# A change to a kernel

A Trainium2 kernel in Tile. Each change is traced through the code before it is run; then its result is given, and at the end why.

## The inputs

From the reference program:

~~~python
D_MODEL = 2048
BATCH = 1
SEQ = 256
DEPTH = 2
D_MIX = D_MODEL
DIFF_WIDTH = D_MIX // 2
DIFF_HEAD_DIM = 128
DIFF_V_DIM = 2 * DIFF_HEAD_DIM
DIFF_HEADS = DIFF_WIDTH // DIFF_V_DIM
MLA_V = 128
MLA_HEADS = (D_MIX - DIFF_WIDTH) // MLA_V
MLA_NOPE = 128
MLA_ROPE = 64
Q_LORA = D_MODEL // 4
KV_LORA = D_MODEL // 8
D_FF = 4 * D_MODEL
NUM_BUCKETS = 32
MAX_DISTANCE = 128
ROPE_THETA = 10000.0
Q_BLOCK = 128
EPS = 1e-6
DIFF_Q_COLS = DIFF_HEADS * 2 * DIFF_HEAD_DIM
DIFF_K_COLS = DIFF_HEADS * 2 * DIFF_HEAD_DIM
DIFF_V_COLS = DIFF_HEADS * DIFF_V_DIM
OFF_DQ = 0
OFF_DK = OFF_DQ + DIFF_Q_COLS
OFF_DV = OFF_DK + DIFF_K_COLS
OFF_CQ = OFF_DV + DIFF_V_COLS
OFF_CKV = OFF_CQ + Q_LORA
OFF_KR = OFF_CKV + KV_LORA
IN_COLS = OFF_KR + MLA_ROPE
kernel_name = "hybrid_diffattn_mla_encoder"
_drawn_inputs = setup_inputs
def setup_inputs(seed: int = 0) -> dict:
    key = jax.random.key(seed)
    ks = jax.random.split(key, 24)
    f32 = jnp.float32
    def nrm(k, shape, scale):
        return jax.random.normal(k, shape, f32) * scale
    x = jax.random.normal(ks[0], (BATCH, SEQ, D_MODEL), f32)
    c = jax.random.normal(ks[1], (BATCH, D_MODEL), f32)
    offset = jax.random.randint(ks[2], (BATCH,), 0, 1024, dtype=jnp.int32)
    positions = (offset[:, None] + jnp.arange(SEQ, dtype=jnp.int32)[None, :]).astype(jnp.int32)
    return {
        "x": x,
        "c": c,
        "positions": positions,
        "rel_bias_table": nrm(ks[3], (NUM_BUCKETS, DIFF_HEADS), 0.5),
        "w_ada": nrm(ks[4], (DEPTH, D_MODEL, 6 * D_MODEL), D_MODEL ** -0.5),
        "b_ada": nrm(ks[5], (DEPTH, 6 * D_MODEL), 0.02),
        "w_in": nrm(ks[6], (DEPTH, D_MODEL, IN_COLS), D_MODEL ** -0.5),
        "diff_lambda_q1": nrm(ks[7], (DEPTH, DIFF_HEAD_DIM), 0.1),
        "diff_lambda_k1": nrm(ks[8], (DEPTH, DIFF_HEAD_DIM), 0.1),
        "diff_lambda_q2": nrm(ks[9], (DEPTH, DIFF_HEAD_DIM), 0.1),
        "diff_lambda_k2": nrm(ks[10], (DEPTH, DIFF_HEAD_DIM), 0.1),
        "diff_subln_g": 1.0 + nrm(ks[11], (DEPTH, DIFF_V_DIM), 0.02),
        "q_norm_g": 1.0 + nrm(ks[12], (DEPTH, Q_LORA), 0.02),
        "w_uq": nrm(ks[13], (DEPTH, Q_LORA, MLA_HEADS * (MLA_NOPE + MLA_ROPE)), Q_LORA ** -0.5),
        "kv_norm_g": 1.0 + nrm(ks[14], (DEPTH, KV_LORA), 0.02),
        "w_ukv": nrm(ks[15], (DEPTH, KV_LORA, MLA_HEADS * (MLA_NOPE + MLA_V)), KV_LORA ** -0.5),
        "w_o": nrm(ks[16], (DEPTH, D_MIX, D_MODEL), D_MIX ** -0.5),
        "w_mlp_in": nrm(ks[17], (DEPTH, D_MODEL, D_FF), D_MODEL ** -0.5),
        "w_mlp_out": nrm(ks[18], (DEPTH, D_FF, D_MODEL), D_FF ** -0.5),
        "final_norm_g": 1.0 + nrm(ks[19], (D_MODEL,), 0.02),
    }
def setup_inputs(seed=0):
    import zlib
    import numpy as np
    out = dict(_drawn_inputs(seed))
    spreads = {}
    factors = {'diff_lambda_k1': 8.0,
     'diff_lambda_q2': 4.538,
     'diff_subln_g': 7.15,
     'q_norm_g': 8.0,
     'kv_norm_g': 8.0,
     'final_norm_g': 2.942}
    for name, (base, spread) in spreads.items():
        noise = np.random.default_rng([zlib.crc32(name.encode()), seed]).standard_normal(out[name].shape)
        drawn = base * np.exp(spread * noise) if base else spread * noise
        out[name] = __import__('jax').numpy.asarray(drawn.astype(out[name].dtype))
    for name, factor in factors.items():
        out[name] = (out[name] * factor).astype(out[name].dtype)
    return out
~~~

## The kernel

This version passes the check below. Parts that the changes do not touch are left out, as marked.

~~~python
import math
from contextlib import ExitStack, nullcontext
from types import SimpleNamespace
import numpy as np
import concourse.bass as bass
from concourse import mybir
from concourse.masks import make_identity
F32 = mybir.dt.float32
F32R = mybir.dt.float32r
I32 = mybir.dt.int32
AF = mybir.ActivationFunctionType
ALU = mybir.AluOpType
AX = mybir.AxisListType
P = 128
T = 256
TX = T + 2
D = 2048
NK = D // P
DEPTH = 2
HD = 4
HM = 8
DFF = 8192
NFB = DFF // D
EPS = 1e-6
INV_D = 1.0 / D
BUCKET_FROM = [0, 1, 2, 3, 4, 5, 6, 7, 8, 12, 16, 23, 32, 46, 64, 91, 129]
INV_FREQ = [
# ... lines 28 to 36 left out
C_DELTA = 0
C_PERM = 32
C_CB = 160
C_W2 = 168
C_FREQ = 176
C_SGN = 177
NCONST = 178
V_BADA = 0
V_SUBLN = 192
V_QG = 196
V_KVG = 204
V_LAM = 208
V_T = 216
V_C = 248
NVEC = 264
def two_pi_parts():
    parts, rest = [], 2.0 * math.pi
    for _ in range(6):
        e = math.floor(math.log2(rest))
        q = 2.0 ** (e - 5)
        part = math.floor(rest / q) * q
        parts.append(part)
        rest -= part
    parts.append(rest)
    return parts
# ... lines 62 to 81 left out
EARLY = {4: (0,), 5: (1,), 6: (2,)}
WHOLE = 6
NAHEAD = 6
NNORM = 12
LATE = 2
TURNED = 0, 0, 2
RATE_A0, RATE_Q, RATE_A3, RATE_O, RATE_A1, RATE_A2, RATE_K, RATE_M, RATE_V = 0.7, 2.7, 1.7, 0.75, 0.5, 0.7, 0.6, 0.68, 1.15
FILL = "0|1|2|3|e|l||r"
class Trunk:
    def __init__(self, ctx, tc, io):
        self.nc, self.tc, self.io = tc.nc, tc, io
        pool = lambda name, bufs, **k: ctx.enter_context(tc.tile_pool(name=name, bufs=bufs, **k))
        self.fp = pool("fp", 1)
        self.wp = pool("wp", 4)
        self.up = pool("up", 40)
# ... lines 97 to 107 left out
    def name(self, s):
        self.n += 1
        return f"{s}_{self.n}"
    def u(self, name, dt=F32):
        return self.up.tile([P, 2, T], dt, tag="u", name=self.name(name))
    def t(self, name, dt=F32):
        return self.tp.tile([P, 2, T], dt, tag="t", name=self.name(name))
    def s(self, name, n=2):
        return self.sp.tile([P, n], F32, tag=f"s{n}", name=self.name(name))
    def bank(self, name):
        return self.pp.tile([P, 2, T], F32, tag="b", name=self.name(name))
    def weights(self, src, width=2048, after=None, first=0):
        nc = self.nc
        raw = self.raw(src, width)
        out = []
        half = width // 2
        for i in range(2):
            v = raw[:, i * half : (i + 1) * half]
            hi = self.wp.tile([P, half], F32R, tag="hi", name=self.name("hi"), bufs=4)
            lo = self.wp.tile([P, half], F32R, tag="lo", name=self.name("lo"), bufs=4)
# ... lines 128 to 134 left out
        self.lo = ins
# ... lines 136 to 141 left out
    def raw(self, src, width):
        raw = self.wp.tile([P, width], F32, tag="raw", name=self.name("raw"), bufs=5)
        self.nc.sync.dma_start(raw, src)
        return raw
    def parts(self, name):
        v = self.u(name, F32R)
        return v[:, 0], v[:, 1], v.rearrange("p a b -> p (a b)")
    def split(self, val, name, wide=False):
        if not wide:
            hi, lo = self.u(name + "h", F32R), self.u(name + "l", F32R)
            self.nc.scalar.activation(hi, val, AF.Copy)
            self.nc.vector.tensor_tensor(lo, val, hi.bitcast(F32), ALU.subtract)
            return [(hi[:, i], lo[:, i]) for i in range(2)]
        out = [self.parts(name) for _ in range(2)]
        for i, (hi, lo, _) in enumerate(out):
            self.nc.scalar.activation(hi, val[:, i], AF.Copy)
            self.nc.vector.tensor_tensor(lo, val[:, i], hi.bitcast(F32), ALU.subtract)
        return out
    def mac(self, ps, w, c, m, x, first, last, shared=False):
        mm = self.nc.tensor.matmul
        hi, lo = w[0][:, c : c + m], w[1][:, c : c + m]
        mm(ps, hi, x[0], start=first, stop=False, skip_group_check=shared)
        mm(ps, hi, x[1], start=False, stop=False, skip_group_check=shared)
        mm(ps, lo, x[0], start=False, stop=last, skip_group_check=shared)
    def tile_cols(self, ps, src, xs, m=P):
        nk = len(xs)
        w = self.weights(src, nk * m)
        per = nk // 2
        for k in range(nk):
            self.mac(ps, w[k // per], (k % per) * m, m, xs[k], k == 0, k == nk - 1)
# ... lines 172 to 180 left out
        part = lambda w, i, k: w[k // per][i][:, (k % per) * P : (k % per) * P + P]
        for ps, w in zip(pss, ws):
            for k, (_, _, both) in enumerate(xs):
                mm(ps.rearrange("p a b -> p (a b)"), part(w, 0, k), both, start=k == 0, stop=False)
        for ps, w in zip(pss, ws):
# ... lines 186 to 188 left out
    def open_banks(self, n):
        return [self.bank("pk") for _ in range(n)]
    def by_k(self, banks, srcs, xs, k0, nk, n=4, whole=None, after=None):
        kpb = srcs[0].shape[-1] // (n * P)
        for b, src in enumerate(srcs):
            width = kpb * n * P
            if whole:
                w = [self.wp.tile([P, n * P], F32, tag=tag, name=self.name("w"), bufs=4) for tag in ("hi", "lo")]
# ... lines 197 to 214 left out
    def tokens_by_k(self, pss, w, xs, first, last):
        mm = self.nc.tensor.matmul
        for k, (x, (hi, lo)) in enumerate(zip(xs, w)):
            for t in range(2):
                xh, xl = (v[:, t * P : (t + 1) * P] for v in x[:2])
                ps = pss[t].rearrange("p a b -> p (a b)")
                mm(ps, xh, hi, start=first and k == 0, stop=False)
                mm(ps, xh, lo, start=False, stop=False)
                mm(ps, xl, hi, start=False, stop=last and k == len(xs) - 1)
    def small(self, src, xs, n):
        w = self.weights(src)
        nk = len(xs)
        per = nk // 2
        for j in range(n):
            if j % 2 == 0:
                ps = self.bank("pss")
            for k in range(nk):
                self.mac(ps[:, j % 2], w[k // per], (k % per) * n * P + j * P, P, xs[k], k == 0, k == nk - 1)
            if j % 2:
                yield ps
    def copy(self, ps, name, scale=1.0):
        t = self.u(name)
        self.copied = self.nc.scalar.activation(t, ps, AF.Copy, scale=scale)
        return t
    def ada_plan(self):
        self.mod, self.macc = {}, {}
        for l in range(DEPTH):
            for g in range(6):
                self.mod[l, g] = self.cp.tile([P, NK], F32, name=f"mod{l}{g}")
                self.macc[l, g] = (self.cp if l else self.fp).tile([P, NK], F32, name=f"macc{l}{g}")
        for l in range(DEPTH):
            for gs in ((0, 1), (2,), (3, 4), (5,)):
                self.ada_todo += [(l, g, 2 * q + i) for q in range(8) for g in gs for i in range(2)]
        self.ada_todo.remove(TURNED)
    def ada_load(self):
        w = self.wp.tile([P, D], F32, tag="raw", name=self.name("ada"), bufs=5)
        l, g, i = self.ada_todo.pop(0)
        self.nc.sync.dma_start(w, self.io["w_ada"][l, NK * g + i])
        self.ada_here.append((w, l, g, i))
    def ada_sums(self, after=None):
# ... lines 255 to 273 left out
    def ada(self, n, after=None):
        self.ada_sums(after)
        for _ in range(n):
            self.ada_load()
            self.ada_sums(after)
    def turned_sum(self):
        w = self.raw(self.io["w_adat"], D)
        out = self.bank("pf")[:, 0, :P]
        for k in range(NK):
            c = self.ccol[:, k : k + 1].broadcast_to([P, P])
            self.nc.tensor.matmul(out, w[:, k * P : (k + 1) * P], c, start=k == 0, stop=k == NK - 1)
        return out
    def ada_need(self, l, g, i, after=None):
        most = self.most
        if (l, g, i) in self.ada_todo + [x[1:] for x in self.ada_here]:
            self.most = None
        if (l, g, i) in self.ada_todo:
            self.ada(self.ada_todo.index((l, g, i)) + 1, after)
        if any(x[1:] == (l, g, i) for x in self.ada_here):
            self.ada_sums()
        self.most = most
    def setup(self):
        nc, io, cp = self.nc, self.io, self.cp
        self.ada_plan()
        self.cond = cp.tile([P, D], F32, name="cond")
        row = self.wp.tile([1, D], F32, tag="raw", name="c_row", bufs=5)
        nc.sync.dma_start(row, io["c"])
        tab = cp.tile([P, T + 8 + NCONST + NVEC], F32, name="tab")
# ... lines 302 to 305 left out
        self.x = cp.tile([P, NK, T], F32, name="x")
# ... lines 307 to 309 left out
        for n in (D, 2 * P):
            self.mean[n] = cp.tile([P, P], F32, name=f"mean{n}")
            nc.gpsimd.memset(self.mean[n], 1.0 / n)
        self.eps = cp.tile([P, 1], F32, name="eps")
        nc.gpsimd.memset(self.eps, EPS)
        self.ident = cp.tile([P, P], F32, name="ident")
        make_identity(nc, self.ident)
        self.ccol = cp.tile([P, NK], F32, name="ccol")
# ... lines 318 to 329 left out
        ps = self.bank("pn")[:, 0]
# ... lines 331 to 337 left out
        r = self.cp.tile([P, T], F32, tag="rstd", name="rstd", bufs=2)
        nc.scalar.activation(r, ps, AF.Sqrt, bias=self.eps)
        return r
    def fills(self):
        m = {"l": self.lambdas, "r": self.rope_setup, "e": lambda: self.bias_out(self.last)}
        m.update({str(a): lambda a=a: self.bias_part(a) for a in range(4)})
        return [(lambda w=w: [m[c]() for c in w]) for w in FILL.split("|")]
    def lambdas(self):
# ... lines 346 to 349 left out
        ps = self.bank("pl")[:, 0, :4]
        nc.tensor.matmul(ps, self.mean[D], v[:, :4], start=True, stop=True)
        nc.scalar.activation(e, ps, AF.Exp, scale=float(D))
        self.lam = self.cp.tile([P, 2], F32, name="lam")
        self.gl = self.cp.tile([P, 2, 2], F32, name="gl")
# ... lines 355 to 363 left out
    def bias_setup(self):
        nc, K, pos = self.nc, self.K, self.pos
        n = T + 8
        half = lambda s, dt=F32: self.up.tile([P, 2 * T], dt, tag="u", name=self.name(s))
# ... lines 368 to 382 left out
        self.bias = self.cp.tile([P, HD, 2, T], F32, tag="bias", name="bias", bufs=1)
        self.bt = fh, fl, lh, ll
    def distances(self, a):
# ... lines 386 to 388 left out
        for t in range(2):
            j = 2 * a + t
            d = self.tp.tile([P, T], F32, tag="t", name=self.name("rt"))
# ... lines 392 to 397 left out
    def bias_part(self, a):
        nc, K = self.nc, self.K
        lh, ll = self.bt[2:]
        half = lambda s, dt=F32: self.up.tile([P, 2 * T], dt, tag="u", name=self.name(s))
        r = self.rel.pop(a)
        ps = self.bank("pb")
# ... lines 404 to 428 left out
    def bias_out(self, after):
        if self.evict is None:
            return
        a, ps = self.evict
        self.evict = None
        for h in range(HD):
            ins = self.nc.scalar.activation(
                self.bias[32 * a : 32 * a + 32, h], ps[32 * h : 32 * h + 32], AF.Copy, scale=-1.0
            )
            self.follow(ins, after)
    def follow(self, ins, after):
        self.tc.add_manual_dep(
            ins.ins, after.ins.name,
            mybir.DependencyInfo(mybir.DependencyClass.NoSync, mybir.DependencyReason.DATA),
            reason="issue order",
        )
    def rope_setup(self):
        nc, K, pos = self.nc, self.K, self.pos
        tl = lambda s: self.tp.tile([P, T], F32, tag="t", name=self.name(s))
# ... lines 448 to 454 left out
        for part in two_pi_parts():
# ... lines 456 to 459 left out
        self.cos = self.cp.tile([P, T], F32, name="cos")
        self.sin = self.cp.tile([P, T], F32, name="sin")
# ... lines 462 to 468 left out
    def sumsq(self, acc, val, alone=False, scale=1.0):
        nc = self.nc
        if alone:
            for i in range(2):
                t = self.tp.tile([P, T], F32, tag="t", name=self.name("sqa"))
# ... lines 474 to 481 left out
        nc.scalar.activation(t, val, AF.Square, scale=scale)
        nc.vector.tensor_tensor(acc[2], acc[2], t, ALU.add)
        return acc
    def rstd(self, acc, n):
        ps, r = self.total(acc, n)
        return self.spread(ps, r), ps[:, 1]
    def total(self, acc, n):
        ps = self.bank("pn")
        acc = acc[:2] + acc[3:]
        for i, a in enumerate(acc):
            self.sums(ps, a, n, i == 0, i == len(acc) - 1)
        return self.root(ps)
    def sums(self, ps, a, n, first, last):
        for t in range(2):
            self.nc.tensor.matmul(
                ps[:, 0, t * P : (t + 1) * P], a[:, t * P : (t + 1) * P], self.mean[n],
                start=first and t == 0, stop=last, skip_group_check=True,
            )
    def root(self, ps):
        nc = self.nc
        r = self.s("root")
        nc.scalar.activation(r, ps[:, 0].rearrange("p (a b) -> p a b", b=P)[:, :, 0], AF.Sqrt, bias=self.eps)
        self.inverse = nc.vector.reciprocal(r, r)
        return ps, r
    def spread(self, ps, r):
        for t in range(2):
            self.nc.tensor.transpose(
                ps[:, 1, t * P : (t + 1) * P], r[:, t : t + 1].broadcast_to([P, P]), self.ident
            )
        out = self.cp.tile([P, T], F32, tag="rstd", name=self.name("rstd"), bufs=2)
        self.nc.scalar.activation(out, ps[:, 1], AF.Copy)
        return out
    def ahead(self, l, sh, sc, src):
        return SimpleNamespace(l=l, sh=sh, sc=sc, src=src, parts=[], banks=None, r=None, ready=0, steps=0)
    def ahead_fill(self, st, ready=0):
        st.ready += ready
        while len(st.parts) < min(st.ready, 2 * st.steps + 6):
            self.ahead_part(st, len(st.parts))
    def ahead_part(self, st, k):
# ... lines 521 to 524 left out
        hi, lo = (self.ap.tile([P, 2, TX], F32R, tag="a", name=self.name(s)) for s in ("ah", "al"))
# ... lines 526 to 533 left out
    def ahead_step(self, st, p):
        if st.banks is None:
            st.banks = [self.bank("pa").rearrange("p a b -> p (a b)") for _ in range(NAHEAD)]
        for i, w in enumerate(self.weights(st.src[p], 2 * NAHEAD * P)):
            k = 2 * p + i
            for j, ps in enumerate(st.banks):
                self.mac(ps[:, :TX], w, j * P, P, st.parts[k], k == 0, k == NK - 1)
        st.steps += 1
        self.ahead_fill(st)
    def ahead_rest(self, st, first, acc, after, loads=0):
# ... lines 544 to 558 left out
    def scaled(self, st, b, out):
        nc = self.nc
        c = self.s("ac")
        for i in range(2):
            ps = st.banks[b + i]
            nc.scalar.activation(c[:, i : i + 1], ps[:, T : T + 1], AF.Copy)
            nc.vector.tensor_tensor(out[:, i], ps[:, :T], st.r, ALU.mult)
        return out, c
    def modulated(self, r, k, sh, sc, whole=None, after=None):
# ... lines 568 to 570 left out
        for i, (hi, lo, _) in enumerate(out):
# ... lines 572 to 575 left out
            nc.scalar.activation(hi, t[:, i], AF.Identity, bias=sh[:, c])
            nc.vector.scalar_tensor_tensor(lo, t[:, i], sh[:, c], hi.bitcast(F32), ALU.add, ALU.subtract)
        if whole is not None:
            f = self.u("hf")
# ... lines 580 to 584 left out
    def latent(self, vals):
        acc = None
        for v in vals:
            acc = self.sumsq(acc, v, scale=2.0 if len(vals) == 2 else 1.0)
        return vals, self.total(acc, D if len(vals) == 2 else 2 * P)
    def latent_rest(self, st, g):
        nc = self.nc
        vals, r = st[0], self.spread(*st[1])
        out = []
        for b, v in enumerate(vals):
            t = self.t("lt")
            for i in range(2):
                k = 2 * b + i
                nc.vector.scalar_tensor_tensor(t[:, i], v[:, i], g[:, k : k + 1], r, ALU.mult, ALU.mult)
            out += self.split(t, "lat")
        return out
    def norm_then_by_k(self, l, acc, sh, sc, src, n, nwhole, fill=(), early=()):
# ... lines 602 to 604 left out
        for p in range(8):
# ... lines 606 to 616 left out
            if p == 0 and not sh:
                tl, tg, ti = TURNED
                self.follow(
                    self.nc.scalar.activation(self.macc[tl, tg][:, ti : ti + 1], turned[:, :1], AF.Copy), self.last
                )
            if p == 5 and not sh:
# ... lines 623 to 640 left out
    def layer(self, l, acc, st):
        nc, io = self.nc, self.io
        qs = 1.0 / math.sqrt(128.0)
        ms = 1.0 / math.sqrt(192.0)
        later = []
        def next_by_k(kqs):
            def f(h):
                if not later:
                    later.extend(self.open_banks(2))
                for kq in kqs:
                    self.by_k(later, [io["w_d"][l, kq]], h, 4 * kq, NK)
            return f
        if l == 0:
            early = {p: next_by_k(kqs) for p, kqs in EARLY.items()}
            h, banks = self.norm_then_by_k(l, acc, 0, 1, io["w_a"], 3, WHOLE, self.fills(), early)
            done = sum(len(k) for k in EARLY.values())
            cqr = [self.copy(ps, "cqr") for ps in banks[:2]]
            ckr = self.copy(banks[2], "ckr")
        else:
            h = acc
            lat = []
            for b in range(0, NAHEAD, 2):
                t, c = self.scaled(st, b, self.u("cr"))
                for i in range(2):
                    nc.scalar.activation(t[:, i], t[:, i], AF.Identity, bias=c[:, i : i + 1])
                lat.append(t)
            cqr, ckr = lat[:2], lat[2]
        self.rate = RATE_A0 if l == 0 else RATE_A1
        q = []
        cq, ckv = [], []
        kk, qn, kn, qr, vm, a, at, v, o = [], [], [], [], [], [], [], [], []
        self.mo = []
        def keys():
            ps = self.bank("pkr")
            self.tile_cols(ps[:, 0], io["w_kr"][l], h)
            self.kr = self.rope_k(ps[:, 0], l)
        def col(i, out, scale):
            def f():
                if i % 2 == 0:
                    self.ps = self.bank("ps")
                self.tile_cols(self.ps[:, i % 2], io["w_t"][l, i], h)
                if i % 2:
                    out.append(self.copy(self.ps, "k", scale))
            return f
        def up_k():
            kn.extend(self.copy(ps, "kn") for ps in self.small(io["w_uk"][l], ckv, 8))
        def up_q(b):
            qn.extend(self.copy(ps, "qn", ms) for ps in self.small(io["w_uq"][l, b], cq, 4))
        def up_r():
            if l:
                qr.extend([self.rope_parts(ps, ms) for ps in self.small(io["w_uq"][l, 2], cq, 4)])
                return
            raw = [self.copy(ps, "qr", ms) for ps in self.small(io["w_uq"][l, 2], cq, 4)]
            self.spun = self.copied
            qr.extend(self.rope_q(x) for x in raw)
        def up_v():
            w = self.weights(io["w_uv"][l], after=None if l else self.spun)
            for cg in range(2):
                pss = [self.bank("pv") for _ in range(2)]
                self.tokens_by_k(pss, [[z[:, 512 * cg : 512 * cg + 512] for z in y] for y in w], ckv, True, True)
                if l:
                    vm.append([self.both(ps, self.vml[:, 2 * cg + t]) for t, ps in enumerate(pss)])
                else:
                    vm.append([self.copy(ps, "vm") for ps in pss])
        def val(cg, kq):
            def f():
                if kq == 0:
                    self.pv = [self.bank("pv") for _ in range(2)]
                w = self.weights(io["w_dv"][l, cg, kq])
                w = [[z[:, 512 * j : 512 * j + 512] for z in y] for y in w for j in range(2)]
                self.tokens_by_k(self.pv, w, h[4 * kq : 4 * kq + 4], kq == 0, kq == 3)
                if kq == 3:
                    v.append([self.copy(ps, "v").rearrange("p a b -> p (a b)") for ps in self.pv])
            return f
        def probs(hd):
            return lambda: a.append(self.diff_probs(l, self.diff_scores(hd, q[hd], kk[hd])))
        def turn(hd):
            return lambda: at.append(self.transposed(a[hd]))
        av = [self.diff_steps(l, hd, at, v, o) for hd in range(HD)]
        heads = [self.mla_steps(l, hm, qn, qr, kn, vm) for hm in range(HM)]
        mla = []
        for i in range(HM + 2):
            for s in range(3):
                if 0 <= i - s < HM:
                    mla.append(heads[i - s][s])
        gkv = self.vec[:, V_KVG + 2 * l : V_KVG + 2 * l + 2]
        gq = self.vec[:, V_QG + 4 * l : V_QG + 4 * l + 4]
        if l == 0:
            next_by_k(range(done, 4))(h)
            q += [self.copy(ps, "q", qs) for ps in banks[3:]]
            lv = self.latent([ckr])
            kk.append(self.copy(later[0], "k", -1.0))
            q.append(self.copy(later[1], "q", qs))
            keys()
            ckv += self.latent_rest(lv, gkv)
            order = [(0, kk, -1.0), (2, kk, -1.0), (4, kk, -1.0)]
            for n, (i, dst, scale) in enumerate(order):
# ... lines 738 to 742 left out
                if n == 0:
                    cq += self.latent_rest(lq, gq)
                a.append(self.diff_probs(l, got, self.copied if n == 2 else None))
        else:
            def two(i, dst, scale):
                ps = self.wides([io["w_q"][0, i + j] for j in range(2)], h)
                dst.append(self.joined(ps, self.u("qk"), scale))
# ... lines 750 to 752 left out
            for hd in range(1, HD):
                two(2 * hd, q, qs)
                if hd == 1:
                    ckv += self.latent_rest(lv, gkv)
                if hd == 2:
                    cq += self.latent_rest(lq, gq)
                probs(hd - 1)()
                two(8 + 2 * hd, kk, -1.0)
                if hd == 1:
                    lq = self.latent(cqr)
            keys()
            self.rate = 0.0
        up_k()
        probs(3)()
        if l:
            self.vml = self.cp.tile([P, HD, 2, T], F32R, tag="bias", name="vml", bufs=1)
        rate = self.rate
        self.rate = 0.0 if l else RATE_Q
        up_q(0)
        self.rate = 0.0 if l else rate
        turn(0)()
        up_r()
        turn(1)()
        if l == 0:
            mla[0]()
            self.rate = RATE_A3
        up_v()
        if l:
            mla[0]()
        turn(2)()
        for f in mla[1 : 2 if l else 3]:
            f()
        up_q(1)
        if l:
            self.rate = RATE_V
            mla[2]()
        turn(3)()
        for f in mla[3:6]:
            f()
        self.interleave(
            [val(cg, kq) for cg in range(2) for kq in range(4)],
            mla[6:] + [av[0][0], av[1][0]],
        )
        acc = None
        g = self.mod[l, 2]
        if l:
            self.rate = RATE_A2
        self.ada_need(l, 2, NK - 1)
        if l == 0:
            self.rate = RATE_O
        banks = self.open_banks(2)
        self.by_k(banks, [io["w_oa"][l, 0]], self.mo, 0, NK)
        for f in (av[0][1], av[1][1], av[2][0], av[3][0]):
            f()
        self.by_k(banks, [io["w_oa"][l, 1]], self.mo, 4, NK)
        av[2][1]()
        av[3][1]()
        o = self.mo + o
        for kq in (2, 3):
            self.by_k(banks, [io["w_oa"][l, kq]], o, 4 * kq, NK)
# ... lines 813 to 816 left out
        with self.tc.manual_schedule(engines={mybir.EngineType.PE}) if l else nullcontext():
# ... lines 818 to 837 left out
            if st:
                h = self.ahead_rest(st, 0, acc, 2, 5)
                first = NAHEAD, lambda: [self.relu2(*self.scaled(st, b, self.t("sum"))) for b in range(0, NAHEAD, 2)]
            else:
                h, banks = self.norm_then_by_k(l, acc, 3, 4, io["w_n0"], 3, 0)
                high = self.high
                first = NNORM, lambda: [
                    self.relu2(b, after=a) for b, a in zip(banks, [high, *self.highs, *self.highs[1:] * 3])
                ]
# ... lines 847 to 849 left out
    def mlp(self, l, h, first, g):
        io = self.io
# ... lines 852 to 855 left out
        held = []
        for fb in range(NFB):
# ... lines 858 to 870 left out
            for cols in ((0, 1), (2,), (3,)) if last else ((0, 1), (2, 3)):
# ... lines 872 to 894 left out
                for c, ps in zip(cols, pss):
                    for t in range(2):
                        flat = ps[t].rearrange("p a b -> p (a b)")
                        if end:
                            self.before = self.end_tile(y[t][c], flat, c, t)
                        elif fb == 0:
                            y[t][c] = self.u("y").rearrange("p a b -> p (a b)")
                            self.nc.scalar.activation(y[t][c], flat, AF.Copy)
                        else:
                            self.nc.vector.tensor_tensor(y[t][c], flat, y[t][c], ALU.add)
        if nxt:
            acc = self.turned(3, y, g, acc, nxt)
            return self.ahead_rest(nxt, 1, acc, 2, 7), nxt
        return y, None
    def end_plan(self, y, g):
        nc = self.nc
        flat = lambda z: z.rearrange("p a b -> p (a b)")
        self.gb, self.fgb = [], []
        self.part = self.cp.tile([P, 4, 2], F32, name="part")
        def rows_of(c):
            def f():
                ps = flat(self.bank("gt"))
                for j in range(4):
                    k = 4 * c + j
                    nc.tensor.transpose(
                        ps[:, j * P : (j + 1) * P], g[:, k : k + 1].broadcast_to([P, P]), self.ident
                    )
                self.gb.append(self.flat_copy(ps, "gb"))
                self.fgb.append(flat(self.u("fgb")))
                nc.sync.dma_start(self.fgb[c], self.io["fg"][:, 512 * c : 512 * c + 512])
            return f
        def turn(c):
            def f():
                for t in range(2):
                    ps = flat(self.bank("xt"))
                    for j in range(4):
                        nc.tensor.transpose(
                            ps[:, j * P : (j + 1) * P], self.x[:, 4 * c + j, t * P : (t + 1) * P], self.ident
                        )
                    nc.vector.tensor_tensor(y[t][c], y[t][c], self.gb[c], ALU.mult)
                    nc.vector.tensor_tensor(y[t][c], ps, y[t][c], ALU.add)
            return f
        both = lambda *fs: lambda: [f() for f in fs]
        return [both(rows_of(0), rows_of(1)), both(rows_of(2), rows_of(3))] + [turn(c) for c in range(4)]
    def flat_copy(self, ps, name):
        t = self.u(name).rearrange("p a b -> p (a b)")
        self.nc.scalar.activation(t, ps, AF.Copy)
        return t
    def end_tile(self, z, ps, c, t):
        nc = self.nc
        flat = lambda v: v.rearrange("p a b -> p (a b)")
# ... lines 946 to 958 left out
        if c == 3:
            r = self.s("rt", 1)
            nc.scalar.activation(r, self.part[:, 3, t : t + 1], AF.Sqrt, bias=self.some[:, t : t + 1], scale=INV_D)
            nc.vector.reciprocal(r, r)
            self.rt.append(r)
        return last
    def end(self, y):
        nc = self.nc
        for t, order, act in ((0, (0, 1, 3, 2), (0, 1)), (1, (0, 2, 1, 3), (2,))):
            r = self.rt[t]
            for c in order:
                z = self.y3 if c == 3 and t == 0 else y[t][c]
                if c in act:
                    nc.scalar.activation(z, z, AF.Copy, scale=r)
                elif c == 3 and t:
                    nc.vector.scalar_tensor_tensor(z, z, r, self.fgb[c], ALU.mult, ALU.mult)
# ... lines 975 to 979 left out
                q.dma_start(self.io["out"][t * P : (t + 1) * P, 512 * c : 512 * c + 512], z)
    def rows(self, pss, w, xs, first, last, apart=False):
        n = len(pss)
        per = len(xs) // 2
        steps = [(k, (t,)) for t in range(2) for k in range(len(xs))] if apart else [(k, (0, 1)) for k in range(len(xs))]
        for k, ts in steps:
# ... lines 986 to 989 left out
            for t in ts:
                tok = slice(t * P, (t + 1) * P)
                out = [ps[t].rearrange("p a b -> p (a b)") for ps in pss]
                part = [slice(512 * j, 512 * j + 512) for j in range(n)]
                mm = self.nc.tensor.matmul
                for j, o in enumerate(out):
                    mm(o, xh[:, tok], hi[:, part[j]], start=start, stop=False)
                for j, o in enumerate(out):
                    mm(o, xh[:, tok], lo[:, part[j]], start=False, stop=False)
                for j, o in enumerate(out):
                    mm(o, xl[:, tok], hi[:, part[j]], start=False, stop=stop)
    def turned(self, c, y, g, acc, nxt=None, last=False):
        for m in range(4 * c, 4 * c + 4, 2):
            ps = self.bank("yt")
            for i in range(2):
                for t in range(2):
                    f = (m + i - 4 * c) * P
                    self.nc.tensor.transpose(ps[:, i, t * P : (t + 1) * P], y[t][c][:, f : f + P], self.ident)
            self.update(m, ps, g)
            acc = self.sumsq(acc, self.x[:, m : m + 2], last and m == NK - 2)
            if nxt:
                self.ahead_fill(nxt, 2)
        return acc
    def interleave(self, heavy, light):
        n, done = len(heavy), 0
        for i, f in enumerate(heavy):
            f()
            upto = (i + 1) * len(light) // n
            for g in light[done:upto]:
                g()
            done = upto
    def update(self, m, ps, g):
        for i in range(2):
            x = self.x[:, m + i]
            p = ps[i] if isinstance(ps, list) else ps[:, i]
            self.nc.vector.scalar_tensor_tensor(x, p, g[:, m + i : m + i + 1], x, ALU.mult, ALU.add)
    def joined(self, ps, out, scale=1.0):
        for i in range(2):
            t = out[:, i]
            self.nc.scalar.activation(t, ps[i][:, 0], AF.Copy, scale=scale)
            if scale == 1.0:
                self.nc.vector.tensor_tensor(t, ps[i][:, 1], t, ALU.add)
            else:
                self.nc.vector.scalar_tensor_tensor(t, ps[i][:, 1], scale, t, ALU.mult, ALU.add)
        return out
    def relu2(self, ps, bias=None, after=None):
        r = self.t("relu")
        if bias is None:
            ins = self.nc.scalar.activation(r, ps, AF.Relu)
            if after is not None:
                self.follow(ins, after)
        else:
            for i in range(2):
                self.nc.scalar.activation(r[:, i], ps[:, i], AF.Relu, bias=bias[:, i : i + 1])
        self.nc.scalar.activation(r, r, AF.Square)
        return self.split(r, "hid", True)
    def rope_k(self, ps, l):
        nc = self.nc
# ... lines 1048 to 1058 left out
    def rope_q(self, raw):
        nc = self.nc
        ps = self.bank("pqr")
        flat = lambda x: x.rearrange("p a b -> p (a b)")
        nc.tensor.matmul(flat(ps), self.K[:, C_PERM : C_PERM + P], flat(raw), start=True, stop=True)
        t = self.t("qrt")
        wide = lambda x: x.unsqueeze(1).broadcast_to([P, 2, T])
        nc.vector.tensor_tensor(t, ps, wide(self.sin), ALU.mult)
        nc.vector.tensor_tensor(raw, raw, wide(self.cos), ALU.mult)
        nc.vector.tensor_tensor(raw, raw, t, ALU.add)
        return raw
    def both(self, val, lo, name="hp"):
        hi = self.u(name, F32R)
        self.nc.scalar.activation(hi, val, AF.Copy)
        self.nc.vector.tensor_tensor(lo, val, hi.bitcast(F32), ALU.subtract)
        return hi, lo
    def rope_parts(self, ps, scale):
        nc = self.nc
        flat = lambda x: x.rearrange("p a b -> p (a b)")
        wide = lambda x: x.unsqueeze(1).broadcast_to([P, 2, T])
        if not hasattr(self, "perm"):
            self.perm = self.cp.tile([P, P], F32R, name="perm")
            self.follow(nc.scalar.activation(self.perm, self.K[:, C_PERM : C_PERM + P], AF.Copy), self.copied)
        hi, lo, c = self.t("qrh", F32R), self.t("qrl", F32R), self.t("qrc")
        nc.scalar.activation(hi, ps, AF.Copy, scale=scale)
        nc.vector.scalar_tensor_tensor(lo, ps, scale, hi.bitcast(F32), ALU.mult, ALU.subtract)
        nc.vector.scalar_tensor_tensor(c, ps, scale, wide(self.cos), ALU.mult, ALU.mult)
        out = self.bank("pqr")
        nc.tensor.matmul(flat(out), self.perm, flat(hi), start=True, stop=False)
        nc.tensor.matmul(flat(out), self.perm, flat(lo), start=False, stop=True)
        t = self.t("qrt")
        nc.vector.tensor_tensor(t, out, wide(self.sin), ALU.mult)
        nc.vector.tensor_tensor(c, c, t, ALU.add)
        return self.both(c, self.u("qrl", F32R))
    def softmax_parts(self, s, least, after=None):
        nc = self.nc
        tot, r = self.s("tot"), self.s("r")
        for t in range(2):
            ins = nc.scalar.activation(
                s[:, t], s[:, t], AF.Exp, bias=least[:, t : t + 1], scale=-1.0, accum_out=tot[:, t : t + 1]
            )
            if after is not None:
                self.follow(ins, after)
        nc.vector.reciprocal(r, tot)
        return r
    def diff_scores(self, hd, q, k):
        nc = self.nc
        out = []
        for m in range(2):
            ps = self.bank("psc")
            s, mx = self.t("s"), self.s("mx")
            for t in range(2):
                nc.tensor.matmul(ps[:, t], q[:, m, t * P : (t + 1) * P], k[:, m], start=True, stop=True)
                nc.vector.tensor_tensor_reduce(
                    s[:, t], ps[:, t], self.bias[:, hd, t], 1.0, 3.0e38, ALU.add, ALU.min, mx[:, t : t + 1]
# ... lines 1114 to 1116 left out
    def diff_probs(self, l, scores, after=None):
        nc = self.nc
        ps_ = [s for s, _ in scores]
        rs = [self.softmax_parts(s, mx, after) for s, mx in scores]
        c1 = self.s("c1")
        nc.vector.tensor_scalar(c1, rs[1], self.lam[:, l : l + 1], None, ALU.mult)
        a = self.u("a")
        for t in range(2):
            nc.vector.tensor_scalar(ps_[1][:, t], ps_[1][:, t], c1[:, t : t + 1], None, ALU.mult)
            nc.vector.scalar_tensor_tensor(a[:, t], ps_[0][:, t], rs[0][:, t : t + 1], ps_[1][:, t], ALU.mult, ALU.subtract)
        return a
    def transposed(self, a, parts=0):
        pt = self.bank("pt")
        for kt in range(2):
            for t in range(2):
                self.nc.tensor.transpose(pt[:, kt, t * P : (t + 1) * P], a[:, t, kt * P : (kt + 1) * P], self.ident)
        return self.both(pt, self.t("aTl", F32R), "aTh") if parts else self.copy(pt, "aT")
    def diff_steps(self, l, hd, at, v, out):
        nc = self.nc
        st = {}
        def values():
# ... lines 1138 to 1150 left out
            for t in range(2):
                nc.scalar.activation(o[:, t], po[:, t], AF.Copy, scale=r[:, t : t + 1])
            st["o"] = o
        def turn():
            o = st["o"]
            pt = self.bank("pot")
            both = [self.parts("do") for _ in range(2)]
            for d, (hi, lo, _) in enumerate(both):
                for t in range(2):
                    nc.tensor.transpose(pt[:, d, t * P : (t + 1) * P], o[:, t, d * P : (d + 1) * P], self.ident)
                g = self.gl[:, l, d : d + 1]
                nc.scalar.activation(hi, pt[:, d], AF.Copy, scale=g)
                nc.vector.scalar_tensor_tensor(lo, pt[:, d], g, hi.bitcast(F32), ALU.mult, ALU.subtract)
            out.extend(both)
        return values, turn
    def mla_steps(self, l, hm, qn, qr, kn, vm):
        nc = self.nc
        st = {}
        def scores():
            ps = self.bank("psm")
            s, mx = self.t("sm"), self.s("mxm")
            for t in range(2):
                c = slice(t * P, (t + 1) * P)
                nc.tensor.matmul(ps[:, t], qn[hm // 2][:, hm % 2, c], kn[hm // 2][:, hm % 2], start=True, stop=False)
                if l:
                    (qh, ql), (kh, kl) = ([z[:, j] for z in y] for y, j in ((qr[hm // 4], (hm // 2) % 2), (self.kr, hm % 2)))
                    nc.tensor.matmul(ps[:, t], qh[:, c], kh, start=False, stop=False)
                    nc.tensor.matmul(ps[:, t], ql[:, c], kh, start=False, stop=False)
                    nc.tensor.matmul(ps[:, t], qh[:, c], kl, start=False, stop=True)
                else:
                    nc.tensor.matmul(ps[:, t], qr[hm // 4][:, (hm // 2) % 2, c], self.kr[:, hm % 2], start=False, stop=True)
                nc.vector.tensor_scalar(s[:, t], ps[:, t], -1.0, None, ALU.mult, ALU.min, accum_out=mx[:, t : t + 1])
            r = self.softmax_parts(s, mx)
            for t in range(2):
                nc.scalar.activation(s[:, t], s[:, t], AF.Copy, scale=r[:, t : t + 1])
            st["s"] = s
        def turn():
            st["t"] = self.transposed(st["s"], l)
        def values():
            if hm % 2 == 0:
                self.pom = self.bank("pom")
            for kt in range(2):
                c = (hm % 4) * P
                if l:
                    vh, vl = (z.rearrange("p a b -> p (a b)")[:, c : c + P] for z in vm[hm // 4][kt])
                    ah, al = (z[:, kt] for z in st["t"])
                    out = self.pom[:, hm % 2]
                    nc.tensor.matmul(out, vh, ah, start=kt == 0, stop=False)
                    nc.tensor.matmul(out, vh, al, start=False, stop=False)
                    nc.tensor.matmul(out, vl, ah, start=False, stop=kt == 1)
                    continue
                v = vm[hm // 4][kt].rearrange("p a b -> p (a b)")
                nc.tensor.matmul(self.pom[:, hm % 2], v[:, c : c + P], st["t"][:, kt], start=kt == 0, stop=kt == 1)
            if hm % 2:
                self.mo += self.split(self.pom, "mo", True)
        return scores, turn, values
    def run(self):
        nc = self.nc
        acc, st = self.setup(), None
        for l in range(DEPTH):
            acc, st = self.layer(l, acc, st)
        self.end(acc)
def _ktiles(w):
    k, n = w.shape
    return np.ascontiguousarray(w.reshape(k // P, P, n // P, P).transpose(2, 1, 0, 3)).reshape(n // P, P, k)
def _kquarters(w, c=512, per=4):
    k = w.shape[0] // P
    return np.ascontiguousarray(w.reshape(k // per, per, P, c).transpose(0, 2, 1, 3)).reshape(k // per, P, per * c)
def _second(w, last):
    first, second = np.ascontiguousarray(w[:, :1024]), w[:, 1024:]
    if last:
        second = np.concatenate([_kquarters(np.ascontiguousarray(second[:, :512])), _kquarters(np.ascontiguousarray(second[:, 512:]))])
    else:
        second = _kquarters(np.ascontiguousarray(second), 1024, 2)
    return np.stack([_kquarters(first, 1024, 2), second])
def _layout(i):
# ... lines 1227 to 1232 left out
    posq = np.tile(pos.reshape(8, 32).T, (4, 1))[:, order]
    pos = np.ascontiguousarray(np.concatenate([np.broadcast_to(pos, (P, T)), posq], 1).astype(np.int32, copy=False))
    feat = lambda v, n: v.reshape(n, P).T
    vec = [feat(f["b_ada"][l], 96) for l in range(2)]
    vec += [feat(f["diff_subln_g"][l], 2) for l in range(2)]
# ... lines 1238 to 1243 left out
    assert a["tab"].shape == (P, T + 8 + NCONST + NVEC)
    a["fg"] = np.ascontiguousarray(np.broadcast_to(f["final_norm_g"], (P, D)))
    a["w_ada"] = np.ascontiguousarray(f["w_ada"].transpose(0, 2, 1)).reshape(2, 96, P, D)
    l, g, i = TURNED
    w = f["w_ada"][l][:, (NK * g + i) * P : (NK * g + i + 1) * P]
    a["w_adat"] = np.ascontiguousarray(w.reshape(NK, P, P).transpose(1, 0, 2)).reshape(P, D)
    keep = {k: [] for k in ("w_a", "w_d", "w_t", "w_a1", "w_q", "w_kr", "w_dv", "w_uq", "w_uk", "w_uv", "w_oa", "w_ob", "w_m0", "w_n0", "w_m1", "w_m2")}
    for l in range(2):
        w = f["w_in"][l]
# ... lines 1253 to 1261 left out
        keep["w_dv"].append(np.stack([_kquarters(w[:, 2048 + 512 * g : 2560 + 512 * g]) for g in range(2)]))
        w = f["w_uq"][l].reshape(512, HM, 192)
        nope, rope = w[:, :, :128].reshape(512, 1024), w[:, :, 128:].reshape(512, 512)
        keep["w_uq"].append(np.concatenate([_kquarters(np.ascontiguousarray(z)) for z in (nope[:, :512], nope[:, 512:], rope)]))
        w = f["w_ukv"][l].reshape(256, HM, 256)
        keep["w_uk"].append(_kquarters(np.ascontiguousarray(w[:, :, :128]).reshape(256, 1024), 1024, 2)[0])
        keep["w_uv"].append(_kquarters(np.ascontiguousarray(w[:, :, 128:]).reshape(256, 1024), 1024, 2)[0])
        w = np.concatenate([f["w_o"][l][1024:], f["w_o"][l][:1024]])
# ... lines 1270 to 1282 left out
def kernel(**inputs):
    import concourse.bacc as bacc
    import concourse.tile as tile
    from concourse.bass_utils import run_bass_kernel_spmd
    nc = bacc.Bacc("TRN2", target_bir_lowering=False, num_devices=1, dynamic_dma_scratch_size=2048)
    arrays, io = {}, {}
    for name, a in _layout(inputs).items():
        arrays[f"in_{name}"] = a
        io[name] = nc.dram_tensor(f"in_{name}", a.shape, mybir.dt.from_np(a.dtype), kind="ExternalInput").ap()
    io["out"] = nc.dram_tensor("out_y", (T, D), F32, kind="ExternalOutput").ap()
# ... lines 1293 to 1297 left out
~~~

## The check

Each version is built for the chip and then run in the instruction-level simulator with its race detector on. The run must end, and the outputs must be finite and agree with the reference within bounds. A version can fail by a data race, a semaphore race, a deadlock, NaN or inf, wrong values, a read of memory that it has not written, or a refusal by the build. The simulator fills memory that was never written with NaN and refuses most reads of bytes that still belong to an earlier tile. Tile gives a tile its slot at its first write; tiles of one tag take their slots in the order in which the code first writes them, while other ready work may be reordered; a deadlock over slots is found when the kernel is built.

## Change 1, to the kernel above

~~~diff
--- before.py
+++ after.py
@@ -670,6 +670,7 @@
         cq, ckv = [], []
         kk, qn, kn, qr, vm, a, at, v, o = [], [], [], [], [], [], [], [], []
         self.mo = []
+        spin = []
         def keys():
             ps = self.bank("pkr")
             self.tile_cols(ps[:, 0], io["w_kr"][l], h)
@@ -682,13 +683,20 @@
                 if i % 2:
                     out.append(self.copy(self.ps, "k", scale))
             return f
+        def part(ps, name, scale):
+            if l == 0:
+                return self.copy(ps, name, scale)
+            hi, lo = self.u(name, F32R), self.u(name, F32R)
+            self.copied = nc.scalar.activation(hi, ps, AF.Copy, scale=scale)
+            nc.vector.scalar_tensor_tensor(lo, ps, scale, hi.bitcast(F32), ALU.mult, ALU.subtract)
+            return hi, lo
         def up_k():
-            kn.extend(self.copy(ps, "kn") for ps in self.small(io["w_uk"][l], ckv, 8))
+            kn.extend(part(ps, "kn", 1.0) for ps in self.small(io["w_uk"][l], ckv, 8))
         def up_q(b):
-            qn.extend(self.copy(ps, "qn", ms) for ps in self.small(io["w_uq"][l, b], cq, 4))
+            qn.extend(part(ps, "qn", ms) for ps in self.small(io["w_uq"][l, b], cq, 4))
         def up_r():
             if l:
-                qr.extend([self.rope_parts(ps, ms) for ps in self.small(io["w_uq"][l, 2], cq, 4)])
+                spin.extend([self.rope_parts(ps, ms) for ps in self.small(io["w_uq"][l, 2], cq, 4)])
                 return
             raw = [self.copy(ps, "qr", ms) for ps in self.small(io["w_uq"][l, 2], cq, 4)]
             self.spun = self.copied
@@ -699,6 +707,8 @@
                 pss = [self.bank("pv") for _ in range(2)]
                 self.tokens_by_k(pss, [[z[:, 512 * cg : 512 * cg + 512] for z in y] for y in w], ckv, True, True)
                 if l:
+                    qr.extend(self.rope_turn(*x) for x in spin)
+                    spin.clear()
                     vm.append([self.both(ps, self.vml[:, 2 * cg + t]) for t, ps in enumerate(pss)])
                 else:
                     vm.append([self.copy(ps, "vm") for ps in pss])
@@ -1074,7 +1084,6 @@
         return hi, lo
     def rope_parts(self, ps, scale):
         nc = self.nc
-        flat = lambda x: x.rearrange("p a b -> p (a b)")
         wide = lambda x: x.unsqueeze(1).broadcast_to([P, 2, T])
         if not hasattr(self, "perm"):
             self.perm = self.cp.tile([P, P], F32R, name="perm")
@@ -1083,6 +1092,11 @@
         nc.scalar.activation(hi, ps, AF.Copy, scale=scale)
         nc.vector.scalar_tensor_tensor(lo, ps, scale, hi.bitcast(F32), ALU.mult, ALU.subtract)
         nc.vector.scalar_tensor_tensor(c, ps, scale, wide(self.cos), ALU.mult, ALU.mult)
+        return hi, lo, c
+    def rope_turn(self, hi, lo, c):
+        nc = self.nc
+        flat = lambda x: x.rearrange("p a b -> p (a b)")
+        wide = lambda x: x.unsqueeze(1).broadcast_to([P, 2, T])
         out = self.bank("pqr")
         nc.tensor.matmul(flat(out), self.perm, flat(hi), start=True, stop=False)
         nc.tensor.matmul(flat(out), self.perm, flat(lo), start=False, stop=True)
@@ -1171,7 +1185,13 @@
             s, mx = self.t("sm"), self.s("mxm")
             for t in range(2):
                 c = slice(t * P, (t + 1) * P)
-                nc.tensor.matmul(ps[:, t], qn[hm // 2][:, hm % 2, c], kn[hm // 2][:, hm % 2], start=True, stop=False)
+                if l:
+                    (qh, ql), (kh, kl) = ([z[:, hm % 2] for z in y[hm // 2]] for y in (qn, kn))
+                    nc.tensor.matmul(ps[:, t], qh[:, c], kh, start=True, stop=False)
+                    nc.tensor.matmul(ps[:, t], ql[:, c], kh, start=False, stop=False)
+                    nc.tensor.matmul(ps[:, t], qh[:, c], kl, start=False, stop=False)
+                else:
+                    nc.tensor.matmul(ps[:, t], qn[hm // 2][:, hm % 2, c], kn[hm // 2][:, hm % 2], start=True, stop=False)
                 if l:
                     (qh, ql), (kh, kl) = ([z[:, j] for z in y] for y, j in ((qr[hm // 4], (hm // 2) % 2), (self.kr, hm % 2)))
                     nc.tensor.matmul(ps[:, t], qh[:, c], kh, start=False, stop=False)
~~~

### Trace

1. Hunks in order:
 - `spin = []` is a new list per layer.
 - `part` makes hi and lo F32R tiles of tag "u" for layer 1. `up_k` and `up_q` use it.
 - `up_r` in layer 1 now stores triples in `spin`.
 - `up_v` in layer 1 calls `rope_turn` on them after the `tokens_by_k` of each `cg`, then clears the list.
 - `rope_parts` is cut in two. The first part returns three "t" tiles; the second takes bank "pqr", a "t" tile and two "u" tiles.
 - `mla_steps.scores` in layer 1 runs three matmuls for the nope part instead of one.

2. Are the new operands legal? `part` has ScalarE read a PSUM bank and write SBUF. VectorE reads one PSUM tensor `ps` and one SBUF tensor `hi`, so only one tensor input is in PSUM, as the PSUM page of the Trainium skill requires. The product form is the one `rope_parts` already had. With scale 1.0, lo = ps - hi. The matmul operands are F32R on both sides. This closes.

3. Is the accumulation group sound? Per t, the order is qh*kh with `start=True`, then ql*kh, qh*kl, and three rope matmuls, the last with `stop=True`. All write `ps[:, t]`. Half t=1 starts only after half t=0 has stopped, so clearing the bank's bits harms no open group. The inner names `qh, ql, kh, kl` are rebound after their last nope use. The indices are `hm // 2` (0..3) in lists of 4 pairs, and `z[:, hm % 2]` is [P, T]. Values come out right.

4. Does `rope_turn` see written data? `up_r()` comes before `up_v()` and fills two triples. At `cg` = 0 both are turned and `qr` receives two (hi, lo) pairs; at `cg` = 1 the list is empty. `qr` is first read by `mla[0]()`, which layer 1 calls after `up_v()`. `self.perm` is written in `rope_parts`. This closes.

5. "t" slots: six tiles (hi, lo, c twice) now stay open across `turn(1)`, which takes only a bank and a "u" tile. The seventh, "qrt", is written after the matmuls that end hi and lo of the first triple, so six slots suffice. The number of "t" slots is in `__init__`'s left-out lines. This stays undecided.

6. "u" slots: the pool has 40. Which tiles are open in layer 1? `h` is used by `wides`, whose loop takes `(_, _, both)` and multiplies a whole [P, 512] operand, so each of the 16 entries carries hi and lo side by side in one 2 KiB tile. The printed maker of that form is `parts`, which takes a "u" tile. `ahead_part` makes separate `ah` and `al` tiles of width TX, which lack that form. `ahead_rest` and `modulated` are partly left out, so this rests on the form.

7. Could 16 such tiles sit elsewhere? Bytes per partition: "u" 81920, raw 40960, hi and lo 32768, x 16384, cond 8192, bias 8192, tab 2824, cos and sin 2048, rstd 2048, means 1024, ident 512, perm 512. The sum is 197384. Another 32768 gives 230152, above the 229376 bytes of a 224 KiB partition, before "t" and "a" are counted. So `h` belongs in "u": 16 slots, held until `val`, which runs in the last `interleave`.

8. Count in tag order up to the first `turn` of MLA head 0 (`mla[2]`, tile "aTh"). Open then:
 - `h` 16.
 - `a`/`at` 4: at0, at1, at2 are waiting for `av`; a3 is waiting for `turn(3)`, which comes after `mla[2]`.
 - `kn` 8 (4 before the change).
 - `qn` 8 after `up_q(1)` (4 before).
 - `qr` 4: `both` takes a hi, and its lo argument is `self.u("qrl")`.
 - `vm` hi 4 (the lo parts are in `vml`).
 - "aTh" 1.
 
 That is 45, leaving out `kr`, whose home in `rope_k` is not shown, and taking `ckv` and `cq` as already free.

9. What can be freed before "aTh"? `scores` of heads 0 and 1 (`mla[0]`, `mla[1]`) are the last readers of `qn[0]` and `kn[0]`: 4 tiles. That leaves 41 against 40. If `kr` holds two "u" tiles it is 43. Before the change the same point gives 37 - 2 = 35 (37 with `kr`), which fits and agrees with the passing code.

10. Can reordering rescue it? Question: can head 2's scores run early and free nothing more is needed? `qn[1]` and `kn[1]` are freed only by the scores of heads 2 and 3. Their "sm" tiles are tag "t", and their order is sm0, sm1, aTl0, sm2. `both` writes `lo` (aTl0) from `hi` (aTh0), so sm2 may not be first written before aTh0 has a slot. Head 2's bank can be filled but not drained. This closes that exit.

11. Can `val` run early and free `h`? Its "pv" banks come in tag "b" after the "pom" bank of head 0's `values`, which reads `st["t"]`, that is aTh0 and aTl0. That bank's first write cannot occur, so the "pv" banks of `val` cannot be first written either. `at` tiles are freed only by `av`, which needs `v` from `val`. `vm` is freed by `values`, which needs aTh0. `qr[0]` serves heads 0 to 3, so it also needs scores of heads 2 and 3. No open tile can be released without the slot that is being waited for.

12. Could the tail of `up_q(1)` give relief? `cq` is already counted as free after its matmuls, and the `a3` to `at3` exchange comes later in tag order and gains nothing. The cycle stands: aTh0 waits for a "u" slot, and every holder waits for aTh0.

13. Weighing: values, operand rules and write order hold in steps 2 to 4. The fault met first is the slot cycle on tag "u", raised by eight extra `kn`/`qn` tiles, found when the kernel is built and independent of timing. The uncertainty is where the left-out lines place `h` in layer 1; steps 6 and 7 point to "u". The forecast is a deadlock over slots.

Verdict before the run: it deadlocks (chance of passing: 24 in 100).

### Result

The version deadlocked.

~~~text
DeadlockException: Deadlock detected!
Tile ah_2393_13609 (needed by I-13611, InstTensorCopy from kernel.py::527) is waiting for a slot of tag 'a' of pool 'ap' (bufs=6); all of that tag's slots are held by ah_2304_13042, ah_2306_13050, ah_2308_13058, al_2305_13043, al_2307_13051, al_2309_13059.
Tile qn_2104_11966 (needed by I-11968, InstTensorScalarPtr from kernel.py::691) is waiting for a slot of tag 'u' of pool 'up' (bufs=40); all of that tag's slots are held by aT_2045_11693, aT_2060_11774, aT_2088_11875, h_1769_10192, h_1770_10193, h_1779_10255, h_1780_10256, h_1789_10318, h_1790_10319, h_1797_10373, h_1798_10374, h_1805_10428, h_1806_10429, h_1814_10485, h_1815_10486, h_1817_10494, h_1818_10495, h_1820_10503, h_1821_10504, hp_2003_11507, hp_2071_11807, hp_2075_11817, hp_2076_11820, hp_2077_11823, hp_2080_11840, hp_2081_11843, kn_2013_11550, kn_2014_11551, kn_2016_11567, kn_2017_ [cut]
Tile hi_2153_12183 (needed by I-12185, InstActivation from kernel.py::128) is waiting for a slot of tag 'hi' of pool 'wp' (bufs=4); all of that tag's slots are held by hi_2122_12029, hi_2124_12033, hi_2136_12098, hi_2138_12102.
Tile ada_2169_12262 (needed by I-12263, InstDMACopy from kernel.py::252) is waiting for a slot of tag 'raw' of pool 'wp' (bufs=5); all of that tag's slots are held by ada_2140_12108, ada_2141_12110, ada_2157_12194, raw_2152_12181, raw_2164_12251.
If the tiles on a line above must be live at the same time, raise bufs= for their tag or give some of them another tag.
  line 1313, in kernel: with tile.TileContext(nc) as tc, ExitStack() as ctx:
~~~

## Trying a fix

Steps 8 to 12 found this shortage on tag 'u' (bufs=40). It bites sooner, at qn_2104, `lo` in `up_q(1)`; the printed holders, cut after kn_2017_, include sixteen h tiles. Running layer 1's `val` before `up_k` trades those sixteen for four v tiles.

~~~diff
--- before.py
+++ after.py
@@ -772,4 +772,8 @@
                     lq = self.latent(cqr)
             keys()
+            self.rate = RATE_V
+            for cg in range(2):
+                for kq in range(4):
+                    val(cg, kq)()
             self.rate = 0.0
         up_k()
@@ -801,5 +805,5 @@
             f()
         self.interleave(
-            [val(cg, kq) for cg in range(2) for kq in range(4)],
+            [lambda: None] if l else [val(cg, kq) for cg in range(2) for kq in range(4)],
             mla[6:] + [av[0][0], av[1][0]],
         )
~~~

After the early `val` calls no later code of layer 1 reads `h`, so the need on 'u' drops by twelve and stays likely near 36 at `up_v`. The single empty heavy step still runs every light step. The risk is the left-out pacing in `weights`: loads of tag 'raw' started under `RATE_V` may stay pending through `up_k`. Their number is likely below the five slots, so a pass is more likely than not. Chance of passing: 77 in 100.

The patched version passed the check.

The run confirms the cure for the check: layer 1 builds and passes with every hi and lo of `part` kept; the patched version was not run on a chip. It gives up the interleaving of layer 1's `val` with the MLA steps. No run tested the move of `RATE_V` alone, or showed the "near 36" count; the pacing of `weights` was a guess at left-out lines. Raising `bufs` of tag 'u' or giving some tiles another tag, as the message proposes, was not tried.

## Why change 1 failed

Deciding rule, from the checker: tiles of one tag get slots in the order in which the code first writes them, and a slot comes back only after the last use of the tile that holds it. A wait is a deadlock when each such last use needs, directly or through the order of another tag, the waiting tile or one behind it. Before the change the one-tile `kn` and `qn` left room while `h` stayed open.

On a chip. The build stops while the instructions are being ordered, so no program exists and nothing reaches a chip.

The trace in hindsight. The forecast was right. Step 8, with step 9, decided it: doubled `kn` and `qn` overfill tag "u".

Step 9's "41 against 40" leaves out `kr` and includes `a3`, which the printed part of the name-ordered list does not show in its place. Without `a3` and with two tiles for `kr`, which a full tag suggests, it is 42 at "aTh"; the build had already stopped one tile earlier.

Step 8 holds `a3` open until after `mla[2]`, and step 12 says that its exchange gains nothing. With `a3` absent, its slot had come back: the transposes of `turn(3)` need only a bank and could run ahead. That slot did not suffice. Step 10 closes head 2 by its undrained bank, but filling a bank is enough to finish reading `qn[1]` and `kn[1]`; what holds them is head 3, whose bank comes after "pom".

Step 12's cycle begins one tile late: `aTh0` queues behind the reported wait. Step 11 is right that `val` cannot run early in the order as written, but its last sentence, that no open tile can be released, misses `a3`.

Steps 6 and 7 placed `h` by inference, and the message bears them out. The doubt of step 5 over tag "t" is settled by the pass, since the patched version keeps the same `rope_turn`.

To carry over. When a change adds tiles to a shared tag or keeps them open longer, recount the live tiles of that tag at each first write from the first changed tile on. Where they exceed the slots, check that enough holders can finish without the waiting tile or one behind it.
